# Transformer layer: gated delta rule, sparse attention, cross-attention, gated feed-forward

A Trainium2 kernel in raw Bass, and a series of changes to it. Each change is traced through the code, then its result is given.

The kernel drives each engine from its own instruction stream and orders the streams with hand-written semaphores. The sync engine streams weight units into a ring of three `WR` slots; the gpsimd engine splits each into a high and a low `F32R` part in `WS`, and the tensor engine forms three products per term in PSUM. Norms, delta-rule attention, top-k sparse attention and cross-attention follow one another, and the attention outputs are added into the residual `X` through `down_pe` and `down_dve`. The feed-forward part is a `Fori` of 11 passes with two column blocks `f` each: `Silu` writes `sil`, a multiply writes `prod`, and a copy and a subtract split `prod` into `AS`. The counts `f_sil`, `f_prod`, `f_hi` and `f_lo` start at 1 and order these steps between engines and from pass to pass.

## The inputs

The reference program's inputs, by name, type and shape:

~~~text
x: float32 [1, 1024, 1024]
mem: float32 [1, 256, 1024]
g_mix: float32 [1, 1024]
w_in: float32 [1, 1024, 4696]
conv_w: float32 [1, 4, 1536]
a_log: float32 [1, 4]
dt_bias: float32 [1, 4]
g_gdn_out: float32 [1, 128]
g_q_dsa: float32 [1, 64]
g_k_dsa: float32 [1, 64]
w_out: float32 [1, 1024, 1024]
g_xattn: float32 [1, 1024]
g_mem: float32 [1, 1024]
w_xq: float32 [1, 1024, 512]
w_xkv: float32 [1, 1024, 1024]
g_xq: float32 [1, 128]
g_xk: float32 [1, 128]
w_xo: float32 [1, 512, 1024]
g_ffn: float32 [1, 1024]
w_gu: float32 [1, 1024, 5632]
w_down: float32 [1, 2816, 1024]
~~~

## The kernel

This version passes the check below. Parts that the changes do not touch are left out, as marked.

~~~python
from contextlib import ExitStack
import concourse.bass as bass
from concourse import mybir
F32 = mybir.dt.float32
F32R = mybir.dt.float32r
ALU = mybir.AluOpType
ACT = mybir.ActivationFunctionType
AX = mybir.AxisListType.X
P = 128
SEQ, D, N_MEM = 1024, 1024, 256
CHUNK = 64
KT = D // P
TT = SEQ // P
BANK = 512
HALVES = SEQ // BANK
EPS = 1e-6
GH, GD = 4, 128
SH, SD = 8, 64
IH = 16
TOPK = 256
XH = 4
D_FF = 2816
KB = 1024
BIG = 1e30
TAKEN = -3e38
N_SMALL = 88
C_QKV, C_Z, C_B, C_DQ, C_DK, C_DV, C_IQ, C_IK = 0, 1536, 2048, 2056, 2568, 3080, 3592, 4616
EOFF = [P * t * (t + 1) // 2 for t in range(TT + 1)]
PAIRS = [(7, 2), (6, 3), (5, 4)]
ROUNDS = TOPK // 8
FFG = D_FF // 256
RING = 3
class Steps:
    def __init__(self, sem, names):
        self.sem, self.names, self.n = sem, list(names), 0
        self.at = {x: i + 1 for i, x in enumerate(self.names)}
    def value(self, name, rnd=0):
        return rnd * len(self.names) + self.at[name]
    def mark(self, ins, name, rnd=0):
        self.n += 1
        assert self.n == self.value(name, rnd), (name, rnd, self.n)
        ins.then_inc(self.sem, 1)
        return ins
    def wait(self, eng, name, rnd=0):
        eng.wait_ge(self.sem, self.value(name, rnd))
def chunks(n):
    return [(c, min(BANK, n - c)) for c in range(0, n, BANK)]
def build_layer(nc, x, mem, g_mix, w_in, conv_w, a_log, dt_bias, g_gdn_out, g_q_dsa, g_k_dsa, w_out,
                g_xattn, g_mem, w_xq, w_xkv, g_xq, g_xk, w_xo, g_ffn, w_gu, w_down, out):
    ctx = ExitStack()
    with ctx:
        base = (nc.sbuf_base + 63) // 64 * 64
        def at(name, shape, kb, dt=F32):
            return nc.alloc_sbuf_tensor_at(name, shape, dt, offset=base + int(kb * KB))
        def sem(name):
            return ctx.enter_context(nc.semaphore(name))
        def steps(name, names):
            return Steps(sem(name), names)
        ps = ctx.enter_context(nc.psum_tensor("ps", [P, 8, BANK], F32))
        z_dram = nc.dram_tensor("z_spill", (GH, P, SEQ), F32, kind="Internal").ap()
        d_dram = nc.dram_tensor("dsa_spill", (12, P, SEQ), F32, kind="Internal").ap()
        cur = [0.0]
        def small(name, cols):
            t = at(name, [P, cols], cur[0])
            cur[0] += (cols * 4 + 31) // 32 * 32 / KB
            return t
        ident = small("ident", P)
        Ublk = small("Ublk", P)
        Mblk = small("Mblk", P)
        Us = small("Us", CHUNK)
        Ms = small("Ms", CHUNK)
        I64 = small("I64", CHUNK)
        Lev = small("Lev", 6 * CHUNK)
        negdist = small("negdist", SEQ)
        g_at = cur[0]
        gB = small("gB", D)
        half_ones = small("half_ones", 2 * P)
        blk2 = small("blk2", 2)
        ones1 = small("ones1", 2)
        zero1 = small("zero1", 2)
        eps_t = small("eps_t", 2)
        wba = small("wba", TT * 24)
        top8 = small("top8", 16)
        ss = small("ss", 128)
        sd = small("sd", 128)
        rs = small("rs", 128)
        beta = small("beta", 32)
        gdec = small("gdec", 32)
        nbed = small("nbed", 32)
        erem = small("erem", 32)
        lastb = small("lastb", 64)
        gtmp = small("gtmp", 32 * 4)
        dtB = small("dtB", 4)
        alB = small("alB", 4)
        sm8 = small("sm8", 64)
        zs = small("zs", BANK)
        gj = small("gj", P)
        stage = small("stage", P)
        cols_t = small("cols_t", 56)
        assert cur[0] <= 20, cur[0]
        WR = at("WR", [P, RING, 1024], 20)
        WS = at("WS", [P, RING, 2, 1024], 32, F32R)
        HS = at("HS", [P, 2, KT, SEQ], 56, F32R)
        X = at("X", [P, TT, D], 120)
        xn = at("xn", [P, 2, D], 152)
        junk = at("junk", [P, 2, D], 160)
        score = at("score", [P, EOFF[TT]], 168)
        qI = at("qI", [P, 2, SEQ], 186)
        kI = at("kI", [P, SEQ], 194)
        relu = at("relu", [P, 3, BANK], 198)
        wT = at("wT", [24, SEQ], 120)
        QKV = at("QKV", [P, 12, SEQ], 120)
        raw = at("raw", [P, 2, SEQ + 4], 186)
        cacc = at("cacc", [P, 2, SEQ], 195)
        sqg = at("sqg", [P, 8, SEQ], 56)
        kdec = at("kdec", [P, 2, 8 * P], 56)
# ... lines 117 to 128 left out
        S = at("S", [P, 2, BANK], 116)
# ... lines 130 to 138 left out
        PT = at("PT", [P, 2, SEQ], 72)
        dtok = at("dtok", [P, BANK], 80)
        L = at("L", [P, 3, SEQ], 104)
        M0 = at("M0", [P, 2, D], 186)
        MS = at("MS", [P, 2, KT, N_MEM], 168, F32R)
# ... lines 144 to 151 left out
        AS = at("AS", [P, 2, 2, SEQ], 168, F32R)
# ... lines 153 to 157 left out
        def cols_of(w, c, n=P):
            return w[:, bass.ds(c, n)].rearrange("(k p) c -> p k c", p=P)
        units = ["small"]
        units += [cols_of(w_in0, C_IQ + a * P) for a in range(8)]
        N_QKV = len(units)
        units += [cols_of(w_in0, C_QKV + a * P) for a in range(12)]
        N_Z = len(units)
        units += [cols_of(w_in0, C_Z + a * P) for a in range(4)]
        units += [cols_of(w_in0, C_DQ + a * P) for a in range(12)]
        N_OUT = len(units)
        units += [w_out0[k * P:(k + 1) * P, :] for k in range(8)]
        N_KV = len(units)
        units += [cols_of(w_xkv0, a * P) for a in range(8)]
        N_XQ = len(units)
        units += [cols_of(w_xq0, a * P) for a in range(4)]
        N_XO = len(units)
        units += [w_xo0[k * P:(k + 1) * P, :] for k in range(4)]
        N_FF = len(units)
        PER = 6
# ... lines 177 to 185 left out
        UPS_FF, PAIRS_FF = len(ups), len(pairs)
        landed = [sem(f"w_landed{i}") for i in range(RING)]
        landed_at, have = [], [0] * RING
        for n in range(N_FF):
            have[n % RING] += 32 if n == 0 else 16
            landed_at.append(have[n % RING])
        w_hi = sem("w_hi")
        w_split = sem("w_split")
        unit_done = sem("unit_done")
# ... lines 195 to 203 left out
        def meet(i, eng):
            meetings[i] += 1
            eng.drain().then_inc(met, 1)
            eng.wait_ge(met, 3 * meetings[i])
        a_chain, d_chain, p_chain = sem("act_chain"), sem("dve_chain"), sem("pool_chain")
        linked = {"a": 0, "d": 0, "p": 0}
        def link(key, eng, chain, ins):
            linked[key] += 1
            ins.then_inc(chain, 1)
            eng.wait_ge(chain, linked[key])
        class Norm:
            def __init__(self, tag, X, n, dst, ready):
                self.X, self.n, self.dst, self.ready = X, n, dst, ready
                self.ss, self.sd, self.rs, self.xn, self.tr, self.hi, self.lo = (
                    sem(f"{tag}_{x}") for x in ("ss", "sd", "rs", "xn", "tr", "hi", "lo"))
        def dst_of(m, part, t, j):
            return m.dst[:, part, 4 * j:4 * j + 4, t * P:(t + 1) * P]
        def blocks(bank):
            return ps[:, bank, :].rearrange("p (k c) -> p k c", c=P)
        def norm_act(act, m):
            def evac(t):
                for j in range(2):
                    act.wait_ge(m.tr, 2 * t + j + 1)
                    act.activation(dst_of(m, 0, t, j), blocks(2 * (t % 4) + j), ACT.Copy).then_inc(m.hi, 1)
            for t in range(m.n):
                m.ready(act, t)
                if t >= 2:
                    act.wait_ge(m.ss, t - 1)
                act.activation(junk[:, t % 2, :], m.X[:, t, :], ACT.Square,
                               accum_out=ss[:, t:t + 1]).then_inc(m.ss, 1)
                act.wait_ge(m.ss, t + 1)
                act.activation(sd[:, t:t + 1], ss[:, t:t + 1], ACT.Sqrt, bias=eps_t[:, 0:1],
                               scale=1.0 / D).then_inc(m.sd, 1)
                if t:
                    evac(t - 1)
            evac(m.n - 1)
        def norm_dve(dve, m, g_count):
            def lo(t):
                for j in range(2):
                    dve.wait_ge(m.hi, 2 * t + j + 1)
                    dve.tensor_tensor(dst_of(m, 1, t, j), blocks(2 * (t % 4) + j),
                                      dst_of(m, 0, t, j).bitcast(F32), ALU.subtract).then_inc(m.lo, 1)
            dve.wait_ge(gB_in, 16 * g_count)
            for t in range(m.n):
                dve.wait_ge(m.sd, t + 1)
                dve.reciprocal(rs[:, t:t + 1], sd[:, t:t + 1]).then_inc(m.rs, 1)
                dve.wait_ge(m.rs, t + 1)
                if t >= 2:
                    dve.wait_ge(m.tr, 2 * (t - 1))
                dve.scalar_tensor_tensor(xn[:, t % 2, :], m.X[:, t, :], rs[:, t:t + 1], gB[:, :],
                                         ALU.mult, ALU.mult).then_inc(m.xn, 1)
                if t:
                    lo(t - 1)
            lo(m.n - 1)
# ... lines 258 to 267 left out
        def up_pe(pe, n, src, width, ncol=P):
# ... lines 269 to 272 left out
            for half, (c, w) in enumerate(chunks(width)):
                acc = ps[0:ncol, 2 * (m % 2) + half, 0:w]
                for k in range(KT):
                    hi, lo = (WS[:, n % RING, s, k * ncol:(k + 1) * ncol] for s in (0, 1))
                    pe.matmul(acc, lo, src[:, 0, k, c:c + w], start=(k == 0), stop=False)
                    pe.matmul(acc, hi, src[:, 1, k, c:c + w], start=False, stop=False)
                    mm = pe.matmul(acc, hi, src[:, 0, k, c:c + w], start=False, stop=(k == KT - 1))
            mm.then_inc(unit_done, 1)
        def up_bank(n, half):
            return ps[:, 2 * (ups[n] % 2) + half, :]
        def down_pe(pe, slots, split, blk, lhs, ready):
            for r in range(4):
                for s in range(2):
                    if r == 0:
                        pe.wait_ge(w_split, split - 1 + s)
                        ready(s)
                    for q in range(4):
                        t, h = (4 * r + q) // 2, q % 2
                        if s == 0 and (r or blk is not None):
                            pe.wait_ge(down_add, (0 if blk is None else blk) + 4 * r + q - 3)
                        whi, wlo = (WS[:, slots[s], a, h * BANK:(h + 1) * BANK] for a in (0, 1))
                        xhi, xlo = lhs(s, t)
                        acc = ps[:, 4 + q, :]
                        pe.matmul(acc, xlo, whi, start=(s == 0), stop=False)
                        pe.matmul(acc, xhi, wlo, start=False, stop=False)
                        mm = pe.matmul(acc, xhi, whi, start=False, stop=(s == 1))
                        if s == 1:
                            mm.then_inc(down_out, 1)
        def down_dve(dve, blk, first=False):
            for o in range(16):
                t, h = o // 2, o % 2
                dve.wait_ge(down_out, blk + o + 1)
                if not first:
                    dve.wait_ge(down_add, blk + o - 15)
                xs = X[:, t, h * BANK:(h + 1) * BANK]
                dve.tensor_tensor(xs, xs, ps[:, 4 + o % 4, :], ALU.add).then_inc(down_add, 1)
        small_ev = sem("small_evac")
        wba_tr, wba_ev = sem("wba_tr"), sem("wba_ev")
# ... lines 311 to 315 left out
        PER_A = len(entries) // 8
        PER_J = PER_A // 2
# ... lines 318 to 322 left out
        cols_sb = sem("cols_sb")
        norm1 = Norm("n1", X, TT, HS, lambda e, t: e.wait_ge(x_in[t // 2], 16))
        norm_m = Norm("nm", M0, 2, MS, lambda e, t: e.wait_ge(m_in, 16))
        m_in = sem("mem_in")
        norm2 = Norm("n2", X, TT, HS, lambda e, t: e.wait_ge(down_add, 16 * 3 + 2 * t + 2))
        norm3 = Norm("n3", X, TT, HS, lambda e, t: e.wait_ge(down_add, 16 * 5 + 2 * t + 2))
        LV = range(1, 6)
        g0p = steps("g0_pe", ["stat", "sums"] + [f"bc{e}" for e in range(16)])
# ... lines 331 to 365 left out
        xo_, xohi, xolo = sem("xa_o"), sem("xa_ohi"), sem("xa_olo")
        f_sil, f_prod, f_hi, f_lo = sem("ff_silu"), sem("ff_prod"), sem("ff_hi"), sem("ff_lo")
        out_sem = sem("out_stored")
        def bc(ap, shape):
            return ap.to_broadcast(shape)
        def unit_b(t, c0, n):
            return t[:, c0:c0 + n].unsqueeze(2)
        MEET_GDN, MEET_DSA = 3, 5
# ... lines 374 to 426 left out
            sp.dma_start(M0[:, :, :], mem[0].rearrange("(t p) d -> p t d", p=P)).then_inc(m_in, 16)
            for n in range(N_OUT + 2 * RING, N_KV + 2 * RING):
                load(n)
            sp.wait_ge(norm_m.xn, 2)
            sp.dma_start(gB[:, :], g_xattn[0:1, :].to_broadcast([P, D])).then_inc(gB_in, 16)
            for n in range(N_KV + 2 * RING, N_XQ + 2 * RING):
                load(n)
            sp.wait_ge(norm2.xn, TT)
            sp.dma_start(gB[:, :], g_ffn[0:1, :].to_broadcast([P, D])).then_inc(gB_in, 16)
            for n in range(N_XQ + 2 * RING, N_FF):
                load(n)
            with sp.Fori(0, FFG) as g:
                for j in range(PER):
                    slot = (N_FF + j) % RING
                    sp.wait_ge(w_split, g * PER + (N_FF + j + 1 - RING))
                    if j < 4:
                        c = g * 256 + (j // 2) * P + (j % 2) * D_FF
                        sp.dma_start(WR[:, slot, :].rearrange("p (k c) -> p k c", c=P),
                                     cols_of(w_gu0, c)).then_inc(landed[slot], 16)
                    else:
                        sp.dma_start(WR[:, slot, :], w_dn0[bass.ds(g * 256 + (j - 4) * P, P), :]).then_inc(landed[slot], 16)
            for t in range(TT):
                sp.wait_ge(down_add, 16 * (PAIRS_FF + FFG - 1) + 2 * t + 2)
                sp.dma_start(out[0, t * P:(t + 1) * P, :], X[:, t, :]).then_inc(out_sem, 16)
            sp.wait_ge(out_sem, 16 * TT)
        @block.gpsimd
        def _(pool):
            def step(ins):
                link("p", pool, p_chain, ins)
            def select(tile, pattern, base_, cm, op=ALU.is_ge, fill=0.0):
                step(pool.affine_select(out=tile, in_=tile, pattern=pattern, compare_op=op, fill=fill,
                                        base=base_, channel_multiplier=cm))
            pool.memset(eps_t[:, :], EPS)
            step(pool.memset(ident[:, :], 0.0))
            select(ident[:, :], [[-1, P]], 0, 1, ALU.not_equal, 1.0)
            pool.memset(ones1[:, :], 1.0)
            pool.memset(zero1[:, :], 0.0)
            pool.memset(blk2[:, :], 0.0)
            pool.memset(half_ones[:, :], 0.0)
            pool.memset(Lev[:, :], 0.0)
            pool.memset(Mblk[:, :], 1.0)
            step(pool.memset(Ublk[:, :], 1.0))
            pool.drain().then_inc(consts, 1)
            def split(n_split, slot, land, free, cols):
                pool.wait_ge(landed[slot], land)
                if free is not None:
                    pool.wait_ge(free[0], free[1])
                hi, lo, w = WS[:, slot, 0, 0:cols], WS[:, slot, 1, 0:cols], WR[:, slot, 0:cols]
                pool.tensor_tensor(hi, w, bc(zero1[:, 0:1], [P, cols]), ALU.add).then_inc(w_hi, 1)
                pool.wait_ge(w_hi, n_split + 1)
                pool.tensor_tensor(lo, w, hi.bitcast(F32), ALU.subtract).then_inc(w_split, 1)
            def split_of(n):
                free = None
                if n >= RING:
                    kind, count = freed[n - RING]
                    free = (unit_done, count) if kind == "up" else (down_out, 16 * count)
                split(n, n % RING, landed_at[n], free, KT * N_SMALL if n == 0 else 1024)
            for n in range(RING):
                split_of(n)
            select(Ublk[:, :], [[1, P]], 0, -1)
            step(pool.memset(Ublk[0:CHUNK, CHUNK:P], 0.0))
            select(Mblk[:, :], [[-1, P]], -1, 1)
            step(pool.memset(Mblk[CHUNK:P, 0:CHUNK], 0.0))
            pool.memset(half_ones[0:CHUNK, 0:P], 1.0)
            pool.memset(half_ones[CHUNK:P, P:2 * P], 1.0)
            pool.memset(blk2[0:CHUNK, 0:1], 1.0)
            pool.memset(blk2[CHUNK:P, 1:2], 1.0)
            for r in (0, CHUNK):
                rows = slice(r, r + CHUNK)
                for dst, src in ((Us, Ublk), (Ms, Mblk), (I64, ident)):
                    pool.tensor_copy(dst[rows, :], src[rows, r:r + CHUNK])
                for s in range(6):
                    w = 1 << s
                    lev = Lev[rows, s * CHUNK:(s + 1) * CHUNK].rearrange("p (b c) -> p b c", c=2 * w)[:, :, 0:w]
                    nb = CHUNK // (2 * w)
                    step(pool.memset(lev, 1.0))
                    select(lev, [[-2 * w, nb], [0, w]], -w, 1)
                    select(lev, [[2 * w, nb], [0, w]], 2 * w - 1, -1)
            step(pool.iota(negdist[:, :], pattern=[[-1, SEQ]], base=SEQ - P, channel_multiplier=1,
                           allow_small_or_imprecise_dtypes=True))
            pool.drain().then_inc(consts, 1)
            for n in range(RING, N_FF):
                split_of(n)
            land0 = [have[i] for i in range(RING)]
            with pool.Fori(0, FFG) as g:
                for j in range(PER):
                    slot = (N_FF + j) % RING
                    if j == 0:
                        pool.wait_ge(down_out, g * 16 + 16 * (PAIRS_FF - 1))
                        free = (unit_done, g * 4 + UPS_FF)
                    elif j < RING:
# ... lines 518 to 521 left out
        def tap(u, k):
            return cols_t[:, k * 12 + u:k * 12 + u + 1]
        gO, gQ, gK, gXQ, gXK = (cols_t[:, c:c + 1] for c in (48, 53, 50, 54, 52))
        def wcol(c0, n):
            return wba[:, :].rearrange("p (t c) -> p t c", c=24)[:, :, c0:c0 + n]
        def th(t, c0=0):
            return t[:, c0:c0 + 32].rearrange("p (t h) -> p t h", h=4)
        def rows_of(c):
            r0 = CHUNK * (c % 2)
            return c // 4, slice(r0, r0 + CHUNK), r0, 4 * ((c % 4) // 2)
        @block.tensor
        def _(pe):
# ... lines 534 to 584 left out
            def per_unit(b, fn):
                for ul in range(8):
                    for par in range(2):
                        r = slice(CHUNK * par, CHUNK * par + CHUNK)
                        mm = fn(ul, par, r)
                return mm
            def prep(b, stage_no):
                B = b % 2
# ... lines 593 to 604 left out
                    def gq(bank, src):
                        def fn(ul, par, r):
                            c0 = (2 * b + ul // 4) * P + par * CHUNK
                            c = slice(c0, c0 + CHUNK)
                            return pe.matmul(ps[r, bank, ul * CHUNK:(ul + 1) * CHUNK], QKV[:, 4 + ul % 4, c],
                                             QKV[:, src + ul % 4, c], start=True, stop=True)
                        return fn
# ... lines 612 to 616 left out
                elif stage_no == 2:
# ... lines 618 to 624 left out
                    gd.wait(pe, "X0", b)
                    gp.mark(per_unit(b, lambda ul, par, r: pe.matmul(
                        ps[r, 0, ul * CHUNK:(ul + 1) * CHUNK], Xm[r, ul * CHUNK:(ul + 1) * CHUNK], I64[r, :],
                        start=True, stop=True)), "x0", b)
                elif stage_no < 8:
                    s = stage_no - 2
                    gd.wait(pe, f"X{s}", b)
                    def tri(bank, lhs, rhs):
                        return per_unit(b, lambda ul, par, r: pe.matmul(
                            ps[r, bank, ul * CHUNK:(ul + 1) * CHUNK], lhs[r, ul * CHUNK:(ul + 1) * CHUNK],
                            rhs[r, ul * CHUNK:(ul + 1) * CHUNK], start=True, stop=True))
# ... lines 636 to 653 left out
            def scan(c):
                b, r, r0, u0 = rows_of(c)
                B = b % 2
# ... lines 657 to 689 left out
            def post(t):
                td.wait(pe, "on", t)
                if t:
                    td.wait(pe, "y", t - 1)
                for h in range(4):
                    mm = pe.transpose(ps[:, 7, h * P:(h + 1) * P], otok[:, t % 2, h * P:(h + 1) * P], ident[:, :])
                tp.mark(mm, "tr", t)
# ... lines 697 to 751 left out
            def out_tr(t):
                pe.wait_ge(dnd, t + 1)
                for a in range(4):
                    mm = pe.transpose(ps[:, 6 + t % 2, a * P:(a + 1) * P], dtok[:, a * P:(a + 1) * P], ident[:, :])
                mm.then_inc(dtr, 1)
            N = len(heads)
# ... lines 758 to 770 left out
            for p in range(4):
                n = N_OUT + 2 * p
                down_pe(pe, [n % RING, (n + 1) % RING], n + 2, 16 * p if p else None,
                        lambda s, t: [HS[:, a, 2 * p + s, t * P:(t + 1) * P] for a in (0, 1)],
                        lambda s: pe.wait_ge(hs_lo, 2 * p + s + 1))
            norm_pe(pe, norm_m)
            pe.wait_ge(norm_m.lo, 4)
# ... lines 778 to 820 left out
            def xlogits(t):
                if t >= 2:
                    pe.wait_ge(xex, 4 * (t - 1))
                for h in range(4):
                    b0 = 2 * (t % 2) + h // 2
                    mm = pe.matmul(ps[:, b0, (h % 2) * N_MEM:(h % 2 + 1) * N_MEM], qX[:, h, t * P:(t + 1) * P],
                                   kX[:, h, :], start=True, stop=True)
                mm.then_inc(xlg, 1)
            xlogits(0)
            for t in range(TT):
                if t + 1 < TT:
                    xlogits(t + 1)
                pe.wait_ge(xpn, t + 1)
                for j in range(2):
                    if t:
                        pe.wait_ge(xpte, 2 * (t - 1) + j + 1)
                    for q in range(4):
                        mm = pe.transpose(ps[:, 4 + j, q * P:(q + 1) * P],
                                          Pb[:, t % 2, (4 * j + q) * P:(4 * j + q + 1) * P], ident[:, :])
                    mm.then_inc(xptr, 1)
                if t % 4 == 3:
                    g = t // 4
                    pe.wait_ge(xpte, 2 * t + 2)
                    for h in range(4):
                        i = 4 * g + h
                        if i >= 2:
                            pe.wait_ge(xolo, i - 1)
                        for mt in range(2):
                            mm = pe.matmul(ps[:, 6 + i % 2, :], vXt[:, mt, h * P:(h + 1) * P], PTx[:, h, mt, :],
                                           start=(mt == 0), stop=(mt == 1))
                        mm.then_inc(xo_, 1)
            pe.wait_ge(xpte, 2 * TT)
            pe.wait_ge(xolo, 8)
            for p in range(2):
                n = N_XO + 2 * p
                down_pe(pe, [n % RING, (n + 1) % RING], n + 2, 16 * (4 + p),
                        lambda s, t: [HS[:, a, 2 * p + s, t * P:(t + 1) * P] for a in (0, 1)],
                        lambda s: None)
            norm_pe(pe, norm3)
            pe.wait_ge(norm3.lo, 2 * TT)
            with pe.Fori(0, FFG) as g:
                for j in range(4):
                    slot, b0 = (N_FF + j) % RING, 2 * (j % 2)
                    pe.wait_ge(w_split, g * PER + (N_FF + j + 1))
                    if j % 2 == 0:
                        pe.wait_ge(f_sil, g * 4 + (2 * (j // 2) + 1))
                    else:
                        pe.wait_ge(f_prod, g * 4 + (2 * (j // 2) + 1))
                    for half in range(HALVES):
                        c = slice(half * BANK, (half + 1) * BANK)
                        for k in range(KT):
                            hi, lo = (WS[:, slot, s, k * P:(k + 1) * P] for s in (0, 1))
                            pe.matmul(ps[:, b0 + half, :], lo, HS[:, 0, k, c], start=(k == 0), stop=False)
                            pe.matmul(ps[:, b0 + half, :], hi, HS[:, 1, k, c], start=False, stop=False)
                            mm = pe.matmul(ps[:, b0 + half, :], hi, HS[:, 0, k, c], start=False, stop=(k == KT - 1))
                    mm.then_inc(unit_done, 1)
                down_pe(pe, [(N_FF + 4) % RING, (N_FF + 5) % RING], g * PER + (N_FF + 6), g * 16 + 16 * PAIRS_FF,
                        lambda s, t: [AS[:, s, a, t * P:(t + 1) * P] for a in (0, 1)],
                        lambda s: pe.wait_ge(f_lo, g * 4 + (2 * s + 3)))
        @block.scalar
        def _(act):
            def clink(ins):
                link("a", act, a_chain, ins)
            act.wait_ge(consts, 1)
            norm_act(act, norm1)
            act.wait_ge(unit_done, 1)
            for half in range(HALVES):
                c = slice(half * BANK, (half + 1) * BANK)
                act.activation(wT[0:24, c], ps[64:88, half, :], ACT.Copy)
                act.activation(kI[0:SD, c], ps[0:SD, half, :], ACT.Copy)
                last = act.activation(kI[SD:P, c], ps[0:SD, half, :], ACT.Copy)
                if half == 1:
                    last.then_inc(small_ev, 1)
            act.wait_ge(small_ev, 1)
            act.sem_inc(up_freed, 1)
            def queries(a):
                act.wait_ge(unit_done, a + 2)
                if a >= 2:
                    act.wait_ge(dots_out, (a - 1) * PER_A)
                for half in range(HALVES):
                    ins = act.activation(qI[:, a % 2, half * BANK:(half + 1) * BANK], up_bank(a + 1, half), ACT.Copy)
                ins.then_inc(qi_ev, 1)
                act.wait_ge(qi_ev, a + 1)
                act.sem_inc(up_freed, 1)
            queries(0)
            act.wait_ge(wba_tr, 1)
            w4 = ps[:, 4, 0:TT * 24].rearrange("p (t c) -> p t c", c=24)
            act.activation(wcol(0, IH), w4[:, :, 0:IH], ACT.Copy, scale=IH ** -0.5 * SD ** -0.5).then_inc(wba_ev, 1)
            act.activation(wcol(IH, 8), w4[:, :, IH:24], ACT.Copy).then_inc(wba_ev, 1)
            act.wait_ge(cols_ev, 1)
            act.activation(cols_t[:, 0:53], ps[:, 5, 0:53], ACT.Copy)
            act.activation(cols_t[:, 53:54], ps[:, 5, 49:50], ACT.Copy, scale=SD ** -0.5)
            act.activation(cols_t[:, 54:55], ps[:, 5, 51:52], ACT.Copy, scale=GD ** -0.5).then_inc(cols_sb, 1)
            for a in range(8):
                if a + 1 < 8:
# ... lines 916 to 922 left out
            def silu_of(u):
                act.wait_ge(conv_ev, u + 1)
                act.activation(QKV[:, u, :], cacc[:, u % 2, :], ACT.Silu).then_inc(silu_ev, 1)
# ... lines 926 to 968 left out
            def prep(b, stage_no):
                B = b % 2
# ... lines 971 to 992 left out
            def scan(c):
                _, r, _, _ = rows_of(c)
                t = c // 2
                sp_.wait(act, "o", c)
                if t >= 2:
                    tp.wait(act, "tr", t - 2)
                act.activation(otok[r, t % 2, :], ps[r, 5, :], ACT.Copy).then_inc(sa_, 1)
# ... lines 1000 to 1019 left out
            def exp_of(i):
                t, h = heads[i]
                n = (t + 1) * P
                act.wait_ge(mx, i + 1)
                if h == 0 and t >= 2:
                    act.wait_ge(drp, t - 1)
                act.activation(L[:, i % 3, 0:n], L[:, i % 3, 0:n], ACT.Exp, bias=sm8[:, i % 4:i % 4 + 1],
                               accum_out=sm8[:, 8 + 8 * (t % 2) + h:9 + 8 * (t % 2) + h]).then_inc(ex, 1)
            def pt_of(i):
                t, h = heads[i]
                if i >= 2:
                    act.wait_ge(pvs, i - 1)
                for k, (c, w) in enumerate(chunks((t + 1) * P)):
                    act.wait_ge(ptr, ptc[i] + k + 1)
                    act.activation(PT[:, i % 2, c:c + w], ps[:, 4 + (ptc[i] + k) % 2, 0:w], ACT.Copy).then_inc(pte, 1)
            N = len(heads)
            def y_tile(t):
                act.wait_ge(dtr, t + 1)
                act.activation(yB[:, :, t * P:(t + 1) * P], blocks(6 + t % 2), ACT.Copy).then_inc(dyb, 1)
# ... lines 1039 to 1065 left out
            for u in range(4):
                n = N_XQ + u
                act.wait_ge(unit_done, ups[n] + 1)
                act.activation(qX[:, u, 0:BANK], up_bank(n, 0), ACT.Copy)
                act.activation(qX[:, u, BANK:SEQ], up_bank(n, 1), ACT.Copy).then_inc(up_freed, 1)
            act.wait_ge(up_freed, ups[N_XO - 1] + 1)
            for u in range(4):
                x0a.mark(act.activation(sqx[:, u, :], qX[:, u, :], ACT.Square), f"sq{u}")
            x0p.wait(act, "stat")
            x0a.mark(act.activation(sd[:, 0:32], ps[:, 4, 0:32], ACT.Sqrt, bias=eps_t[:, 0:1], scale=1.0 / GD), "sd")
            def xprobs(t):
                act.wait_ge(xmx, t + 1)
                if t >= 2:
                    act.wait_ge(xptr, 2 * (t - 1))
                for h in range(4):
                    act.activation(Pb[:, t % 2, h * N_MEM:(h + 1) * N_MEM],
                                   ps[:, 2 * (t % 2) + h // 2, (h % 2) * N_MEM:(h % 2 + 1) * N_MEM], ACT.Exp,
                                   bias=sm8[:, 4 * (t % 2) + h:4 * (t % 2) + h + 1],
                                   accum_out=sm8[:, 8 + 4 * (t % 2) + h:9 + 4 * (t % 2) + h]).then_inc(xex, 1)
            xprobs(0)
            for t in range(TT):
                if t + 1 < TT:
                    xprobs(t + 1)
                if t == 4:
                    act.wait_ge(xo_, 4)
                for j in range(2):
                    act.wait_ge(xptr, 2 * t + j + 1)
                    act.activation(PTx[:, 2 * j:2 * j + 2, :, (t % 4) * P:(t % 4 + 1) * P],
                                   ps[:, 4 + j, :].rearrange("p (h m c) -> p h m c", h=2, c=P), ACT.Copy).then_inc(xpte, 1)
                if t % 4 == 3:
                    for h in range(4):
                        i = t - 3 + h
                        act.wait_ge(xo_, i + 1)
                        act.activation(HS[:, 0, h, (t // 4) * BANK:(t // 4 + 1) * BANK], ps[:, 6 + i % 2, :],
                                       ACT.Copy).then_inc(xohi, 1)
            norm_act(act, norm3)
            for s in (f_sil, f_hi):
                act.sem_inc(s, 1)
            with act.Fori(0, FFG) as g:
                for f in range(2):
                    act.wait_ge(unit_done, g * 4 + (UPS_FF + 2 * f + 1))
                    act.wait_ge(f_prod, g * 4 + (2 * f + 1))
                    for half in range(HALVES):
                        c = slice(half * BANK, (half + 1) * BANK)
                        act.activation(sil[:, c], ps[:, half, :], ACT.Silu).then_inc(f_sil, 1)
                    act.wait_ge(down_out, g * 16 + 16 * PAIRS_FF)
                    for half in range(HALVES):
                        c = slice(half * BANK, (half + 1) * BANK)
                        act.wait_ge(f_prod, g * 4 + (2 * f + half + 2))
                        act.activation(AS[:, f, 0, c], prod[:, c], ACT.Copy).then_inc(f_hi, 1)
        @block.vector
        def _(dve):
            def clink(ins):
                link("d", dve, d_chain, ins)
            norm_dve(dve, norm1, 1)
            dve.wait_ge(wba_ev, 2)
            for e, (a, j, t, c, w) in enumerate(entries):
                acc = score[:, EOFF[t] + c:EOFF[t] + c + w]
                weight = wba[:, t * 24 + 2 * a + j:t * 24 + 2 * a + j + 1]
                dve.wait_ge(relu_out, e + 1)
                if e < PER_J:
                    dve.tensor_scalar(acc, relu[:, e % 3, 0:w], weight, None, ALU.mult).then_inc(acc_out, 1)
                else:
                    dve.wait_ge(acc_out, e + 1 - PER_J)
                    dve.scalar_tensor_tensor(acc, relu[:, e % 3, 0:w], weight, acc, ALU.mult,
                                             ALU.add).then_inc(acc_out, 1)
            dve.wait_ge(acc_out, len(entries))
            for t in range(TT):
                clink(dve.memset(score[0:CHUNK, EOFF[t + 1] - CHUNK:EOFF[t + 1]], TAKEN))
            clink(dve.memset(raw[:, 0, 0:3], 0.0))
            clink(dve.memset(raw[:, 1, 0:3], 0.0))
            taken = [0]
            def top_rounds(count):
                for i in range(taken[0], min(taken[0] + count, len(PAIRS) * ROUNDS)):
                    ts = PAIRS[i // ROUNDS]
                    for k, t in enumerate(ts):
                        if i:
                            dve.wait_ge(topk, 4 * i - 1 + k)
                        dve.max(top8[:, 8 * k:8 * k + 8], score[:, EOFF[t]:EOFF[t + 1]]).then_inc(topk, 1)
                    for k, t in enumerate(ts):
                        dve.wait_ge(topk, 4 * i + 1 + k)
                        s = score[:, EOFF[t]:EOFF[t + 1]]
                        dve.match_replace(s, top8[:, 8 * k:8 * k + 8], s, TAKEN).then_inc(topk, 1)
                    taken[0] = i + 1
            dve.wait_ge(cols_sb, 1)
            for u in range(12):
# ... lines 1152 to 1156 left out
                for k in range(1, 4):
                    ins = dve.scalar_tensor_tensor(y, r[:, k:k + SEQ], tap(u, k), y, ALU.mult, ALU.add)
                    if k < 3:
                        clink(ins)
# ... lines 1161 to 1164 left out
            meet(2, dve)
            g0d.mark(dve.tensor_tensor(th(gtmp), wcol(20, 4), bc(dtB[:, :].unsqueeze(1), [P, TT, 4]), ALU.add), "z")
            g0d.wait(dve, "z")
            g0d.mark(dve.tensor_scalar(gtmp[:, 64:96], gtmp[:, 0:32], 0.0, None, ALU.max), "max")
            g0d.wait(dve, "max")
            g0a.wait(dve, "ln")
            g0d.mark(dve.tensor_tensor(gtmp[:, 64:96], gtmp[:, 64:96], gtmp[:, 32:64], ALU.add), "sp")
            g0d.wait(dve, "sp")
            g0a.wait(dve, "ea")
# ... lines 1174 to 1189 left out
            def v4(t, c0=0):
                return t[:, c0:c0 + 4 * P].rearrange("p (h c) -> p h c", c=P)
            def v8(ap):
                return ap.rearrange("p (u c) -> p u c", c=CHUNK)
            def prep(b, stage_no):
                B = b % 2
# ... lines 1196 to 1255 left out
            def scan(c):
# ... lines 1257 to 1261 left out
                if c:
                    sd_.wait(dve, "Sl", c - 1)
                    sd_.mark(dve.tensor_tensor(new, Sl[:, :], ps[:, 6, :], ALU.add), "S", c)
                else:
                    sd_.mark(dve.tensor_copy(new, ps[:, 6, :]), "S", c)
# ... lines 1267 to 1291 left out
            for t in range(TT):
# ... lines 1293 to 1296 left out
                else:
                    clink(dve.tensor_scalar(s, s, TAKEN, -BIG, ALU.is_gt, ALU.mult))
                    clink(dve.tensor_tensor(s, s, nd, ALU.add))
            meet(2, dve)
            def out_tile(t):
# ... lines 1302 to 1310 left out
            for i, (t, h) in enumerate(heads):
# ... lines 1312 to 1315 left out
                dve.scalar_tensor_tensor(L[:, i % 3, 0:n], score[:, EOFF[t]:EOFF[t + 1]], 2.0 ** -(h + 1),
                                         psf[:, 2 * (i % 2) * BANK:2 * (i % 2) * BANK + n], ALU.mult,
                                         ALU.add).then_inc(Lw, 1)
                dve.wait_ge(Lw, i + 1)
                if i >= 4:
# ... lines 1321 to 1341 left out
            norm_dve(dve, norm2, 3)
            x0a.wait(dve, "sd")
            x0d.mark(dve.reciprocal(rs[:, 0:32], sd[:, 0:32]), "rs")
            for e in range(8):
                u, c = e // 2, slice((e % 2) * BANK, (e % 2 + 1) * BANK)
                x0p.wait(dve, f"bc{e}")
                x0d.mark(dve.scalar_tensor_tensor(qX[:, u, c], qX[:, u, c], gXQ, ps[:, e % 4, :],
                                                  ALU.mult, ALU.mult), f"n{e}")
            def xmax(t):
                dve.wait_ge(xlg, t + 1)
                if t >= 2:
                    dve.wait_ge(xex, 4 * (t - 1))
                dve.tensor_reduce(sm8[:, 4 * (t % 2):4 * (t % 2) + 4],
                                  psf[:, 2 * (t % 2) * BANK:2 * (t % 2 + 1) * BANK].rearrange("p (h c) -> p h c", c=N_MEM),
                                  AX, ALU.max, negate=True).then_inc(xmx, 1)
            xmax(0)
            for t in range(TT):
                if t + 1 < TT:
                    xmax(t + 1)
                dve.wait_ge(xex, 4 * (t + 1))
                if t:
                    dve.wait_ge(xpn, t)
                dve.reciprocal(sm8[:, 24:28], sm8[:, 8 + 4 * (t % 2):12 + 4 * (t % 2)]).then_inc(xr, 1)
                dve.wait_ge(xr, t + 1)
                pv = Pb[:, t % 2, :].rearrange("p (h c) -> p h c", c=N_MEM)
                dve.tensor_tensor(pv, pv, bc(sm8[:, 24:28].unsqueeze(2), [P, 4, N_MEM]), ALU.mult).then_inc(xpn, 1)
                if t % 4 == 3:
                    for h in range(4):
                        i = t - 3 + h
                        c = slice((t // 4) * BANK, (t // 4 + 1) * BANK)
                        dve.wait_ge(xohi, i + 1)
                        dve.tensor_tensor(HS[:, 1, h, c], ps[:, 6 + i % 2, :], HS[:, 0, h, c].bitcast(F32),
                                          ALU.subtract).then_inc(xolo, 1)
            for p in range(2):
                down_dve(dve, 16 * (4 + p))
            norm_dve(dve, norm3, 4)
            for s in (f_prod, f_lo):
                dve.sem_inc(s, 1)
            with dve.Fori(0, FFG) as g:
                for f in range(2):
                    dve.wait_ge(unit_done, g * 4 + (UPS_FF + 2 * f + 2))
                    dve.wait_ge(f_hi, g * 4 + (2 * f + 1))
                    dve.wait_ge(f_lo, g * 4 + (2 * f + 1))
                    for half in range(HALVES):
                        c = slice(half * BANK, (half + 1) * BANK)
                        dve.wait_ge(f_sil, g * 4 + (2 * f + half + 2))
                        dve.tensor_tensor(prod[:, c], sil[:, c], ps[:, 2 + half, :], ALU.mult).then_inc(f_prod, 1)
                    for half in range(HALVES):
                        c = slice(half * BANK, (half + 1) * BANK)
                        dve.wait_ge(f_hi, g * 4 + (2 * f + half + 2))
                        dve.tensor_tensor(AS[:, f, 1, c], prod[:, c], AS[:, f, 0, c].bitcast(F32),
                                          ALU.subtract).then_inc(f_lo, 1)
                down_dve(dve, g * 16 + 16 * PAIRS_FF)
_INS = ["x", "mem", "g_mix", "w_in", "conv_w", "a_log", "dt_bias", "g_gdn_out", "g_q_dsa", "g_k_dsa", "w_out",
        "g_xattn", "g_mem", "w_xq", "w_xkv", "g_xq", "g_xk", "w_xo", "g_ffn", "w_gu", "w_down"]
def kernel(**inputs):
    import numpy as np
    import concourse.bacc as bacc
    from concourse.bass_utils import run_bass_kernel_spmd
    nc = bacc.Bacc("TRN2", target_bir_lowering=False, num_devices=1)
    arrays, args = {}, []
    for name in _INS:
        a = np.ascontiguousarray(inputs[name])
        arrays[f"in_{name}"] = a
        args.append(nc.dram_tensor(f"in_{name}", a.shape, mybir.dt.from_np(a.dtype), kind="ExternalInput").ap())
    out = nc.dram_tensor("out_0", (1, SEQ, D), F32, kind="ExternalOutput").ap()
    build_layer(nc, *args, out)
    r = run_bass_kernel_spmd(nc, [arrays], core_ids=[0])
    return r.results[0]["out_0"]
~~~

## The check

Each version is built for the chip and then run in the instruction-level simulator with its race detector on. The run must end, and the outputs must be finite and agree with the reference within bounds. A version can fail by a data race (a PSUM bank conflict among them), a semaphore race, a deadlock, NaN or inf, wrong values, a read of memory that it has not written, or a refusal by the build. The simulator fills memory that was never written with NaN and refuses most reads of bytes that still belong to an earlier tile.

## Change 1, to the kernel above

~~~diff
--- before.py
+++ after.py
@@ -77,7 +77,6 @@
         half_ones = small("half_ones", 2 * P)
         blk2 = small("blk2", 2)
         ones1 = small("ones1", 2)
-        zero1 = small("zero1", 2)
         eps_t = small("eps_t", 2)
         wba = small("wba", TT * 24)
         top8 = small("top8", 16)
@@ -460,7 +459,6 @@
             step(pool.memset(ident[:, :], 0.0))
             select(ident[:, :], [[-1, P]], 0, 1, ALU.not_equal, 1.0)
             pool.memset(ones1[:, :], 1.0)
-            pool.memset(zero1[:, :], 0.0)
             pool.memset(blk2[:, :], 0.0)
             pool.memset(half_ones[:, :], 0.0)
             pool.memset(Lev[:, :], 0.0)
@@ -472,7 +470,7 @@
                 if free is not None:
                     pool.wait_ge(free[0], free[1])
                 hi, lo, w = WS[:, slot, 0, 0:cols], WS[:, slot, 1, 0:cols], WR[:, slot, 0:cols]
-                pool.tensor_tensor(hi, w, bc(zero1[:, 0:1], [P, cols]), ALU.add).then_inc(w_hi, 1)
+                pool.tensor_copy(hi, w).then_inc(w_hi, 1)
                 pool.wait_ge(w_hi, n_split + 1)
                 pool.tensor_tensor(lo, w, hi.bitcast(F32), ALU.subtract).then_inc(w_split, 1)
             def split_of(n):
@@ -863,9 +861,9 @@
                     slot, b0 = (N_FF + j) % RING, 2 * (j % 2)
                     pe.wait_ge(w_split, g * PER + (N_FF + j + 1))
                     if j % 2 == 0:
-                        pe.wait_ge(f_sil, g * 4 + (2 * (j // 2) + 1))
+                        pe.wait_ge(f_sil, g * 4 + 2 * (j // 2))
                     else:
-                        pe.wait_ge(f_prod, g * 4 + (2 * (j // 2) + 1))
+                        pe.wait_ge(f_prod, g * 4 + 2 * (j // 2))
                     for half in range(HALVES):
                         c = slice(half * BANK, (half + 1) * BANK)
                         for k in range(KT):
@@ -876,7 +874,7 @@
                     mm.then_inc(unit_done, 1)
                 down_pe(pe, [(N_FF + 4) % RING, (N_FF + 5) % RING], g * PER + (N_FF + 6), g * 16 + 16 * PAIRS_FF,
                         lambda s, t: [AS[:, s, a, t * P:(t + 1) * P] for a in (0, 1)],
-                        lambda s: pe.wait_ge(f_lo, g * 4 + (2 * s + 3)))
+                        lambda s: pe.wait_ge(f_lo, g * 4 + (2 * s + 2)))
         @block.scalar
         def _(act):
             def clink(ins):
@@ -1099,19 +1097,17 @@
                         act.activation(HS[:, 0, h, (t // 4) * BANK:(t // 4 + 1) * BANK], ps[:, 6 + i % 2, :],
                                        ACT.Copy).then_inc(xohi, 1)
             norm_act(act, norm3)
-            for s in (f_sil, f_hi):
-                act.sem_inc(s, 1)
             with act.Fori(0, FFG) as g:
                 for f in range(2):
                     act.wait_ge(unit_done, g * 4 + (UPS_FF + 2 * f + 1))
-                    act.wait_ge(f_prod, g * 4 + (2 * f + 1))
+                    act.wait_ge(f_prod, g * 4 + 2 * f)
                     for half in range(HALVES):
                         c = slice(half * BANK, (half + 1) * BANK)
                         act.activation(sil[:, c], ps[:, half, :], ACT.Silu).then_inc(f_sil, 1)
                     act.wait_ge(down_out, g * 16 + 16 * PAIRS_FF)
                     for half in range(HALVES):
                         c = slice(half * BANK, (half + 1) * BANK)
-                        act.wait_ge(f_prod, g * 4 + (2 * f + half + 2))
+                        act.wait_ge(f_prod, g * 4 + (2 * f + half + 1))
                         act.activation(AS[:, f, 0, c], prod[:, c], ACT.Copy).then_inc(f_hi, 1)
         @block.vector
         def _(dve):
@@ -1375,20 +1371,17 @@
             for p in range(2):
                 down_dve(dve, 16 * (4 + p))
             norm_dve(dve, norm3, 4)
-            for s in (f_prod, f_lo):
-                dve.sem_inc(s, 1)
             with dve.Fori(0, FFG) as g:
                 for f in range(2):
                     dve.wait_ge(unit_done, g * 4 + (UPS_FF + 2 * f + 2))
-                    dve.wait_ge(f_hi, g * 4 + (2 * f + 1))
-                    dve.wait_ge(f_lo, g * 4 + (2 * f + 1))
+                    dve.wait_ge(f_hi, g * 4 + 2 * f)
                     for half in range(HALVES):
                         c = slice(half * BANK, (half + 1) * BANK)
-                        dve.wait_ge(f_sil, g * 4 + (2 * f + half + 2))
+                        dve.wait_ge(f_sil, g * 4 + (2 * f + half + 1))
                         dve.tensor_tensor(prod[:, c], sil[:, c], ps[:, 2 + half, :], ALU.mult).then_inc(f_prod, 1)
                     for half in range(HALVES):
                         c = slice(half * BANK, (half + 1) * BANK)
-                        dve.wait_ge(f_hi, g * 4 + (2 * f + half + 2))
+                        dve.wait_ge(f_hi, g * 4 + (2 * f + half + 1))
                         dve.tensor_tensor(AS[:, f, 1, c], prod[:, c], AS[:, f, 0, c].bitcast(F32),
                                           ALU.subtract).then_inc(f_lo, 1)
                 down_dve(dve, g * 16 + 16 * PAIRS_FF)
~~~

The change removes `zero1`, makes `split` fill `hi` by `tensor_copy`, drops the starting increments of `f_sil`, `f_hi`, `f_prod` and `f_lo` with waits renumbered, and deletes the vector `f_lo` wait. Two things are to be checked: whether `hi` holds `w` rounded to `F32R`, and whether each multiply into `prod` stays ordered after the preceding subtracts that read `prod`.

`hi` is the view `WS[:, slot, 0, 0:cols]` of an `F32R` tile, and `w` is the `F32` view `WR[:, slot, 0:cols]`. Adding 0.0 changes no value, so either instruction converts only at the write into `hi`. `pool.wait_ge(w_hi, n_split + 1)` still precedes the subtract that forms `lo`. This place holds.

In pass g = 0 the vector engine issues two multiplies, two subtracts, then the multiply of f = 1, half 0, which overwrites `prod[:, 0:512]`. The subtract of f = 0, half 0 reads those columns and reports only on `f_lo`. Before the overwrite stand waits on `unit_done`, on `f_hi` for 2 and on `f_sil` for 3. The copies and `Silu` await `f_prod`, `unit_done` and `down_out`; the unit matmuls await `w_split`, `f_sil` and `f_prod`. The tensor engine's `f_lo` wait comes later, in `down_pe`.

No wait covers that subtract, so the write to `prod` races with its read. On a chip the vector queue is strict FIFO and another subtract stands between, so the read may well come first; the race detector's rule is broken all the same.

Verdict: it fails with a data race.

Result: the version failed with a data race.

~~~text
RaceCondition: Single-core race (core 0)
WRITE(prod_133) without proper synchronization with prior op READ(prod_133) which is DVE instruction #1289, but this WRITE is only synchronized with DVE instructions through #1288.
Prior Instruction I-13244 : DVE TensorTensor wait:S[ff_hi]>=R[DVE_tmp_13235] out=[dt.float32r@AS_131_set+1024:[[4096, 128], [1, 512]]] in=[dt.float32@prod_133_set:[[1024, 128], [1, 512]], dt.float32@AS_131_set:[[4096, 128], [1, 512]]] op=AluOpType.subtract  update:S[ff_lo]++1
Current Instruction I-13254 : DVE TensorTensor wait:S[ff_silu]>=R[DVE_tmp_13251] out=[dt.float32@prod_133_set:[[1024, 128], [1, 512]]] in=[dt.float32@sil_132_set:[[1024, 128], [1, 512]], dt.float32@ps_set+1024:[[4096, 128], [1, 512]]] op=AluOpType.mult  update:S[ff_prod]++1
~~~

## Change 2, to the kernel above

~~~diff
--- before.py
+++ after.py
@@ -1388,7 +1388,7 @@
                         dve.tensor_tensor(prod[:, c], sil[:, c], ps[:, 2 + half, :], ALU.mult).then_inc(f_prod, 1)
                     for half in range(HALVES):
                         c = slice(half * BANK, (half + 1) * BANK)
-                        dve.wait_ge(f_hi, g * 4 + (2 * f + half + 2))
+                        dve.wait_ge(f_hi, g * 4 + (2 * f + half + 1))
                         dve.tensor_tensor(AS[:, f, 1, c], prod[:, c], AS[:, f, 0, c].bitcast(F32),
                                           ALU.subtract).then_inc(f_lo, 1)
                 down_dve(dve, g * 16 + 16 * PAIRS_FF)
~~~

The change lowers by one the `f_hi` count that the vector engine awaits before each subtract into `AS[:, f, 1, c]`, leaving the starting increments in place. Two things are to be checked: whether the scalar copy into `AS[:, f, 0, c]` of the same half has finished before the subtract reads it, and whether the awaited value agrees with the starting `act.sem_inc` on `f_hi`.

`f_hi` gains 1 with each scalar copy. Counting the starting increment, in pass g = 0 with f = 0 the copy of half 0 raises it to 2 and the copy of half 1 to 3. The lowered line asks for 1 and then 2, so the subtract of half 0 reads `AS[:, 0, 0, 0:512]` without awaiting its copy.

The starting `act.sem_inc` alone supplies the value 1, so the count no longer agrees with it and the first wait orders nothing. The same subtract reads `prod[:, 0:512]`, written by the vector engine's own multiply. The path from that multiply back to the vector engine is `f_prod` at 2, the copy, and `f_hi` at 2. The values awaited instead are `unit_done`, `f_hi` at 1, `f_lo` at 1 and `f_sil` at 2 and 3, and none follows the multiply.

The Trainium skill's VectorE page says that the pipe flush does not make a same-engine read-after-write safe. The subtract therefore races with the multiply over `prod`, its first input, and with the copy over `AS`.

Verdict: it fails with a data race.

Result: the version failed with a data race.

~~~text
RaceCondition: Single-core race (core 0)
READ(prod_134) without proper synchronization with prior op WRITE(prod_134) which is DVE instruction #1287, but this READ is only synchronized with DVE instructions through #1286.
Prior Instruction I-13251 : DVE TensorTensor wait:S[ff_silu]>=R[DVE_tmp_13248] out=[dt.float32@prod_134_set:[[1024, 128], [1, 512]]] in=[dt.float32@sil_133_set:[[1024, 128], [1, 512]], dt.float32@ps_set+1024:[[4096, 128], [1, 512]]] op=AluOpType.mult  update:S[ff_prod]++1
Current Instruction I-13257 : DVE TensorTensor wait:S[ff_hi]>=R[DVE_tmp_13244] out=[dt.float32r@AS_132_set+1024:[[4096, 128], [1, 512]]] in=[dt.float32@prod_134_set:[[1024, 128], [1, 512]], dt.float32@AS_132_set:[[4096, 128], [1, 512]]] op=AluOpType.subtract  update:S[ff_lo]++1
~~~

## Change 3, to the kernel above

~~~diff
--- before.py
+++ after.py
@@ -472,7 +472,7 @@
                 if free is not None:
                     pool.wait_ge(free[0], free[1])
                 hi, lo, w = WS[:, slot, 0, 0:cols], WS[:, slot, 1, 0:cols], WR[:, slot, 0:cols]
-                pool.tensor_tensor(hi, w, bc(zero1[:, 0:1], [P, cols]), ALU.add).then_inc(w_hi, 1)
+                pool.tensor_copy(hi, w).then_inc(w_hi, 1)
                 pool.wait_ge(w_hi, n_split + 1)
                 pool.tensor_tensor(lo, w, hi.bitcast(F32), ALU.subtract).then_inc(w_split, 1)
             def split_of(n):
@@ -863,9 +863,9 @@
                     slot, b0 = (N_FF + j) % RING, 2 * (j % 2)
                     pe.wait_ge(w_split, g * PER + (N_FF + j + 1))
                     if j % 2 == 0:
-                        pe.wait_ge(f_sil, g * 4 + (2 * (j // 2) + 1))
+                        pe.wait_ge(f_sil, g * 4 + 2 * (j // 2))
                     else:
-                        pe.wait_ge(f_prod, g * 4 + (2 * (j // 2) + 1))
+                        pe.wait_ge(f_prod, g * 4 + 2 * (j // 2))
                     for half in range(HALVES):
                         c = slice(half * BANK, (half + 1) * BANK)
                         for k in range(KT):
@@ -876,7 +876,7 @@
                     mm.then_inc(unit_done, 1)
                 down_pe(pe, [(N_FF + 4) % RING, (N_FF + 5) % RING], g * PER + (N_FF + 6), g * 16 + 16 * PAIRS_FF,
                         lambda s, t: [AS[:, s, a, t * P:(t + 1) * P] for a in (0, 1)],
-                        lambda s: pe.wait_ge(f_lo, g * 4 + (2 * s + 3)))
+                        lambda s: pe.wait_ge(f_lo, g * 4 + (2 * s + 2)))
         @block.scalar
         def _(act):
             def clink(ins):
@@ -1099,19 +1099,17 @@
                         act.activation(HS[:, 0, h, (t // 4) * BANK:(t // 4 + 1) * BANK], ps[:, 6 + i % 2, :],
                                        ACT.Copy).then_inc(xohi, 1)
             norm_act(act, norm3)
-            for s in (f_sil, f_hi):
-                act.sem_inc(s, 1)
             with act.Fori(0, FFG) as g:
                 for f in range(2):
                     act.wait_ge(unit_done, g * 4 + (UPS_FF + 2 * f + 1))
-                    act.wait_ge(f_prod, g * 4 + (2 * f + 1))
+                    act.wait_ge(f_prod, g * 4 + 2 * f)
                     for half in range(HALVES):
                         c = slice(half * BANK, (half + 1) * BANK)
                         act.activation(sil[:, c], ps[:, half, :], ACT.Silu).then_inc(f_sil, 1)
                     act.wait_ge(down_out, g * 16 + 16 * PAIRS_FF)
                     for half in range(HALVES):
                         c = slice(half * BANK, (half + 1) * BANK)
-                        act.wait_ge(f_prod, g * 4 + (2 * f + half + 2))
+                        act.wait_ge(f_prod, g * 4 + (2 * f + half + 1))
                         act.activation(AS[:, f, 0, c], prod[:, c], ACT.Copy).then_inc(f_hi, 1)
         @block.vector
         def _(dve):
@@ -1375,20 +1373,18 @@
             for p in range(2):
                 down_dve(dve, 16 * (4 + p))
             norm_dve(dve, norm3, 4)
-            for s in (f_prod, f_lo):
-                dve.sem_inc(s, 1)
             with dve.Fori(0, FFG) as g:
                 for f in range(2):
                     dve.wait_ge(unit_done, g * 4 + (UPS_FF + 2 * f + 2))
-                    dve.wait_ge(f_hi, g * 4 + (2 * f + 1))
-                    dve.wait_ge(f_lo, g * 4 + (2 * f + 1))
+                    dve.wait_ge(f_hi, g * 4 + 2 * f)
+                    dve.wait_ge(f_lo, g * 4 + 2 * f)
                     for half in range(HALVES):
                         c = slice(half * BANK, (half + 1) * BANK)
-                        dve.wait_ge(f_sil, g * 4 + (2 * f + half + 2))
+                        dve.wait_ge(f_sil, g * 4 + (2 * f + half + 1))
                         dve.tensor_tensor(prod[:, c], sil[:, c], ps[:, 2 + half, :], ALU.mult).then_inc(f_prod, 1)
                     for half in range(HALVES):
                         c = slice(half * BANK, (half + 1) * BANK)
-                        dve.wait_ge(f_hi, g * 4 + (2 * f + half + 2))
+                        dve.wait_ge(f_hi, g * 4 + (2 * f + half + 1))
                         dve.tensor_tensor(AS[:, f, 1, c], prod[:, c], AS[:, f, 0, c].bitcast(F32),
                                           ALU.subtract).then_inc(f_lo, 1)
                 down_dve(dve, g * 16 + 16 * PAIRS_FF)
~~~

The change makes `split` fill `hi` by `tensor_copy` instead of adding `zero1`, and removes the starting increments of `f_sil`, `f_hi`, `f_prod` and `f_lo`, lowering their waits by one. Two things are to be checked: whether every wait on those four semaphores still names the same producing instruction, and whether `hi` holds `w` rounded to `F32R`.

Each pass adds 4 to each of the four semaphores. Counted from 0, the instruction of (g, f, half) brings its own to 4g + 2f + half + 1. The vector waits on `f_sil` and on `f_hi` before the subtract ask for that number, as does the scalar `f_prod` wait before the copy. Waits that guard reuse ask for 4g + 2f, reached by the last half of the preceding f; the tensor engine has `j // 2` for f. `down_pe` asks `f_lo` for 4g + 2s + 2, which is both subtracts of f = s.

In pass 0 the zero waits guard no earlier loop work. `Silu` and the multiplies follow `unit_done`, whose matmuls come after `pe.wait_ge(norm3.lo, 2 * TT)`. Every wait names the same producer.

`tensor_copy` reads the `F32` view `w` and writes the `F32R` view `hi`; the dropped addend was 0.0, so the conversion at the write receives the same values. `w_hi` orders that write before `lo` subtracts the written bits, so `hi` and `lo` still make up `w`.

Verdict: it passes the check.

Result: the version passed the check.

## Change 4, to the kernel above

~~~diff
--- before.py
+++ after.py
@@ -1104,7 +1104,7 @@
             with act.Fori(0, FFG) as g:
                 for f in range(2):
                     act.wait_ge(unit_done, g * 4 + (UPS_FF + 2 * f + 1))
-                    act.wait_ge(f_prod, g * 4 + (2 * f + 1))
+                    act.wait_ge(f_prod, g * 4 + 2 * f)
                     for half in range(HALVES):
                         c = slice(half * BANK, (half + 1) * BANK)
                         act.activation(sil[:, c], ps[:, half, :], ACT.Silu).then_inc(f_sil, 1)
~~~

The change lowers by one the `f_prod` count that the scalar engine awaits before the `Silu` writes, leaving the starting increments in place. Two things are to be checked: whether both multiplies of the preceding `f` have read `sil` before `Silu` overwrites it, and whether that ordering also holds from the last `f` of one `Fori` pass to the first of the next.

`f_prod` starts at 1 and each multiply adds 1, so the multiply of (g, f, half) brings it to 4g + 2f + half + 2. The lowered line asks for 4g + 2f, which leaves the preceding half 1 multiply uncounted. The scalar stream, however, has already stood at `act.wait_ge(f_prod, g * 4 + (2 * f + half + 2))` for each copy of the preceding f. For f = 0, half 1 that value is 4g + 3, which includes both multiplies of f = 0. The `Silu` of f = 1 is issued after that wait, so both reads of `sil` have finished before it writes.

The last copy of pass g has f = 1, half 1 and awaits 4g + 5. Both multiplies of f = 1 bring `f_prod` to exactly 4g + 5, so the first `Silu` of pass g + 1 also follows them.

In pass 0 no multiply precedes the first `Silu`. That `Silu` follows `unit_done` at UPS_FF + 1, whose matmuls come after `pe.wait_ge(norm3.lo, 2 * TT)`.

Verdict: it passes the check.

Result: the version passed the check.

## Change 5, to the kernel above

~~~diff
--- before.py
+++ after.py
@@ -876,7 +876,7 @@
                     mm.then_inc(unit_done, 1)
                 down_pe(pe, [(N_FF + 4) % RING, (N_FF + 5) % RING], g * PER + (N_FF + 6), g * 16 + 16 * PAIRS_FF,
                         lambda s, t: [AS[:, s, a, t * P:(t + 1) * P] for a in (0, 1)],
-                        lambda s: pe.wait_ge(f_lo, g * 4 + (2 * s + 3)))
+                        lambda s: pe.wait_ge(f_lo, g * 4 + (2 * s + 2)))
         @block.scalar
         def _(act):
             def clink(ins):
~~~

The change lowers by one the `f_lo` count that the tensor engine awaits in the feed-forward `down_pe` call, leaving the starting increment in place. Two things are to be checked: whether `AS[:, 0, 1, BANK:SEQ]` is written before the `s == 0` matmuls with `t >= 4` read it, and whether `AS[:, 1, 1, BANK:SEQ]` is written before the `s == 1` matmuls with `t >= 4` read it.

`f_lo` starts at 1, so in pass g the lowered wait needs one subtract of the pass for s = 0 (value 4g + 2) and three for s = 1 (value 4g + 4). `ready(s)` runs only at r = 0, and t = (4r + q) // 2 reaches 4 at r = 2. By then the s = 1 wait at r = 0 has passed. Its three subtracts are f = 0 half 0, f = 0 half 1 and f = 1 half 0, so `AS[:, 0, 1, BANK:SEQ]` is written before use.

`AS[:, 1, 1, BANK:SEQ]` comes from the fourth subtract, which that count leaves out. At r = 1, s = 0, q = 0 the tensor engine awaits `down_add` at blk + 1. The value is blk before the pass's adds, so the first add of this pass must have completed. `down_dve` stands after both f in the vector stream, and the Trainium skill's PSUM page calls VectorE's queue strict FIFO. The fourth subtract is therefore done before r = 2, and earlier rows with t below 4 read only half 0, which the counts cover.

Verdict: it passes the check.

Result: the version passed the check.
